# A change to a kernel

A Trainium2 kernel in raw Bass. Each change is traced through the code before it is run; then its result is given, and at the end why.

## The inputs

From the reference program:

~~~python
D_MODEL = 1024
BATCH = 1
SEQ = 512
DEPTH = 1
POOL_WIDTH = D_MODEL // 2
POOL_GROUPS = 4
POOL_GROUP_DIM = POOL_WIDTH // POOL_GROUPS
POOL_WINDOWS = (2, 4, 8, 16)
LRU_WIDTH = D_MODEL
LRU_HEADS = 16
LRU_HEAD_DIM = LRU_WIDTH // LRU_HEADS
CONV_WIDTH = 4
RG_C = 8.0
IN_COLS = POOL_WIDTH + 2 * LRU_WIDTH + 2 * D_MODEL
N_GROUPS = 4
EXP_PER_GROUP = 4
N_EXP = N_GROUPS * EXP_PER_GROUP
TOP_K = 2
D_EXPERT = D_MODEL // 2
EPS = 1e-6
GMLP_WIDTH = 512
GMLP_GROUPS = 8
GMLP_HEAD = GMLP_WIDTH // GMLP_GROUPS
CHUNK = 128
S5_WIDTH = 256
S5_GROUP_CH = 16
S5_GROUPS = S5_WIDTH // S5_GROUP_CH
S5_STATE = 64
P_TOTAL = 2 * GMLP_WIDTH + S5_WIDTH + 2 * D_MODEL
N_EXPERTS = 16
CAPACITY_FACTOR = 2
EXPERT_FF = 2048
_drawn_inputs = setup_inputs
def setup_inputs(seed=0):
    out = dict(first_inputs(seed))
    for name, value in second_inputs(seed + 1).items():
        if name != "x":
            out[name + "_2"] = value
    return out
def setup_inputs(seed=0):
    import zlib
    import numpy as np
    out = dict(_drawn_inputs(seed))
    spreads = {}
    factors = {'pool_scale': 2.757,
     'rg_b_r': 8.0,
     'rg_b_i': 8.0,
     'router_group_b': 4.047,
     'router_expert_b': 4.092,
     'norm1_g_2': 3.02,
     'b_gate_2': 8.0,
     'gmlp_ln_g_2': 5.746,
     'gmlp_ln_b_2': 5.042,
     's5_lam_re_2': 64.0,
     's5_lam_im_2': 22.321,
     's5_log_dt_2': 25.376,
     's5_b_re_2': 34.48,
     's5_b_im_2': 22.747,
     's5_c_re_2': 31.416,
     's5_c_im_2': 30.712,
     's5_b_glu_2': 24.683,
     'norm2_g_2': 3.649,
     'final_g_2': 7.57}
    for name, (base, spread) in spreads.items():
        noise = np.random.default_rng([zlib.crc32(name.encode()), seed]).standard_normal(out[name].shape)
        drawn = base * np.exp(spread * noise) if base else spread * noise
        out[name] = __import__('jax').numpy.asarray(drawn.astype(out[name].dtype))
    for name, factor in factors.items():
        out[name] = (out[name] * factor).astype(out[name].dtype)
    return out
~~~

## The kernel

This version passes the check below. Parts that the changes do not touch are left out, as marked.

~~~python
from contextlib import ExitStack
import concourse.bass as bass
from concourse import mybir
F32 = mybir.dt.float32
BF16 = mybir.dt.bfloat16
U32 = mybir.dt.uint32
ALU = mybir.AluOpType
ACT = mybir.ActivationFunctionType
AX = mybir.AxisListType
P = 128
D = 1024
T = 512
KT = D // P
NS = 4
NX = 3
FEW = 96
PAIR = 2 * FEW
CH = 4096
# ... lines 19 to 30 left out
def offsets(items):
    at, out = 0, {}
# ... lines 33 to 37 left out
O2, N2 = offsets(PK2)
O3, N3 = offsets(PK3)
OC, NC = offsets(CON)
# ... lines 41 to 46 left out
class Rms:
    def __init__(self, sems):
        self.sq, self.sa, self.ss, self.sd, self.xg, self.h = sems
class Turn:
    def __init__(self, sems, u):
        self.x, self.tx, self.ta, self.tv = sems
        self.e, self.t = 8 * u, 12 * u
def sl(i, n=T):
    return slice(i * n, (i + 1) * n)
def build(nc, A, out):
    ctx = ExitStack()
    with ctx:
        PE, AC, DV, PO, SP = nc.tensor, nc.scalar, nc.vector, nc.gpsimd, nc.sync
# ... lines 60 to 62 left out
        def sem(name):
            return ctx.enter_context(nc.semaphore(name))
        ring = sb("ring", NS * CH)
        XT = sb("XT", KT * T)
        con = sb("con", NC)
        ARN = 53100 - (NS * CH + KT * T + NC)
        AR = sb("AR", ARN)
# ... lines 70 to 76 stand in the diff
            return con[:, o:o + w]
        ident, ones, eps = cc("ident"), cc("ones"), cc("eps")
        class Area:
            def __init__(self, at):
                self.at = at
            def __call__(self, n):
                self.at += n
                assert self.at <= ARN, (self.at, ARN)
                return AR[:, self.at - n:self.at]
        s_ring = [sem(f"s_ring{i}") for i in range(NS + 4 + NX)]
        s_con, s_g1, s_p1, s_pn = sem("s_con"), sem("s_g1"), sem("s_p1"), sem("s_p2_p3")
        s_x = [sem(f"s_x{i}") for i in range(3)]
        s_xr, s_gr = sem("s_x_turned"), sem("s_gain_rows")
        s_h2d = sem("s_h2_rows")
        s_out = sem("s_out")
        s_dv, s_po = sem("s_dve_chain"), sem("s_pool_chain")
        dv, po = Count(), Count()
# ... lines 94 to 104 left out
        s_ya, s_pp, s_o = sem("pe_ya"), sem("pe_sevenths"), sem("pe_o")
        fj_g, fj_u, fj_d = sem("moe_gate"), sem("moe_up"), sem("moe_down")
        b_s, b_v, b_u, b_ga, b_ya = sem("pe2_s"), sem("pe2_v"), sem("pe2_u"), sem("pe2_ga"), sem("pe2_ya")
        b_glu, b_yb, b_o = sem("pe2_glu"), sem("pe2_yb"), sem("pe2_o")
        e_gu, e_dn = sem("pe_ec_gu"), sem("pe_ec_down")
        loads, at = [], {}
# ... lines 111 to 145 left out
        load("2gb1", kcols(win2, 2816, 512), s_pp, 182)
        load("2o0", kcols(A["w_out_2"], 0, 512), b_o, 7)
        load("2o1", kcols(A["w_out_2"], 512, 512), b_o, 8)
        n_ec = len(loads)
        for e in range(16):
            for c in range(4):
                load(f"cg{e}.{c}", runs(A["w_gate_2"][e], 256 * c, 2), e_gu, 8 * e + 2 * c + 1)
                load(f"cu{e}.{c}", runs(A["w_up_2"][e], 256 * c, 2), e_gu, 8 * e + 2 * c + 2)
            for c in range(4):
                load(f"cd{e}.{c}", runs(A["w_down_2"][e], 512 * c, 4), e_dn, 4 * e + c + 1)
        RT = 760
        X0 = 2 * KT * T
        X4 = N1 - 2560
# ... lines 159 to 172 stand in the diff
        def weights(name, k):
            n = at[name]
            return place(n)[:, 0:loads[n].width].rearrange("p (k n) -> p k n", k=k), s_ring[slot[n]], 16 * turn[n]
        def sp_load(n):
            s, x = slot[n], loads[n]
            before = [m for m in range(n) if slot[m] == s]
            if before:
                SP.wait_ge(loads[before[-1]].done, loads[before[-1]].count)
            dst = place(n)[:, 0:x.width]
            if len(x.src.shape) == 3:
                dst = dst.rearrange("p (k n) -> p k n", k=x.src.shape[1])
            SP.dma_start(dst, x.src).then_inc(s_ring[s], 16)
        def matmuls(ps, pairs):
            for i, (l, r) in enumerate(pairs):
                x = PE.matmul(ps, l, r, start=i == 0, stop=i == len(pairs) - 1)
            return x
        def cols(w, c0, rhs, nk):
            return [(w[:, k, c0:c0 + P], rhs[:, sl(k)]) for k in range(nk)]
        def idle_products(ps, n):
            for i in range(n):
                PE.matmul(ps[:, 0:384], ident, con[:, 0:384], start=True, stop=True)
        def transposes(ps, srcs):
            for i, s in enumerate(srcs):
                x = PE.transpose(ps[:, sl(i, P)], s, ident)
            return x
# ... lines 198 to 210 left out
        area = Area(0)
# ... lines 212 to 215 left out
        area = Area(X4 + CH)
        M, HT, YB = area(KT * T), area(KT * T), area(KT * T)
        x0 = area.at
        U, XC, T2, I = area(4 * 515), area(2048), area(2048), area(2048)
# ... lines 220 to 249 left out
        UP = [M[:, 528 * g:528 * g + 528] for g in range(4)]
# ... lines 251 to 254 left out
        area = Area(X4 + CH + KT * T)
# ... lines 256 to 258 left out
        g2r, gfr = gr[:, 0:D], gr[:, D:2 * D]
        assert area.at == X5
        H2K = area(4096)
# ... lines 262 to 268 left out
        XF, SQ = area(KT * T), area(D)
        FX = XF
        ss1 = area(4)
# ... lines 272 to 293 left out
        (dt, er, th, kk, sn, sh, em1, r_, co, fr_, fh, fl, nr, qq, cr, ci, r4, ta, tb_) = (
            s5[:, 16 * i:16 * i + 16] for i in range(19))
# ... lines 296 to 305 left out
        Q1, Q2 = Turn(turn_sems, 0), Turn(turn_sems, 1)
# ... lines 307 to 311 left out
        s_la, s_sp, s_pl = sem("act_lam"), sem("dve_softplus"), sem("pool_setup")
# ... lines 313 to 318 left out
        P_LG, P_SL = 4, 5
        A_GE, A_EX = 1, 2
# ... lines 321 to 462 left out
        def dve_c_scaled():
# ... lines 464 to 470 left out
            op(DV.scalar_tensor_tensor(Ci, Ci, -1.0, s2, ALU.mult, ALU.subtract))
        def act_first(p):
            AC.wait_ge(s_pp, 7 * p + 1)
            AC.activation(st_tiles(p)[0][:, 0:256], bank[st_banks(p)[0]][:, 0:256], ACT.Copy).then_inc(s_pa, 1)
        def act_pair(p, f, *bias):
            lo, hi, _ = st_tiles(p)
# ... lines 477 to 479 left out
        def act_turn(R, a, xf, ps, sq, ss):
            AC.wait_ge(R.tx, R.e + 2 * a + 1)
            AC.activation(halves(xf)[:, 0, :, a, :], ps[:, :].rearrange("p (k t) -> p k t", k=4), ACT.Copy).then_inc(R.ta, 1)
            AC.wait_ge(R.x, R.e + 2 * a + 2)
# ... lines 484 to 494 stand in the diff
        def halves(xf):
            return xf.rearrange("p (h k a t) -> p h k a t", h=2, k=4, a=4)
        def pe_turn(R, i, ps):
            PE.wait_ge(R.x, R.e + i + 1)
            transposes(ps, [XT[:, i * T + k * P:i * T + k * P + P] for k in range(4)]).then_inc(R.tx, 1)
        def act_states():
            AC.wait_ge(s_pn, 16)
            AC.activation(dt, p2("ldt"), ACT.Exp).then_inc(s_5a, 1)
# ... lines 503 to 557 left out
        def x_bank(i):
            return (73 + i) % 8
# ... lines 560 to 583 left out
        def pe_front():
# ... lines 585 to 605 left out
            def gates(half):
                for j in range(4):
                    c = 4 * half + j
                    for i, name in enumerate(("wr", "wi")):
                        t = 2 * j + i
                        if t == 0:
                            PE.wait_ge(s_pv, 25 if half else 15)
                        elif t == (0 if half else 3):
                            PE.wait_ge(s_ypo, 4)
                        elif t >= 5:
                            PE.wait_ge(s_sg, 8 * half + t - 4)
                        PE.wait_ge(s_xc, CONVED[c])
                        matmuls(bank[ri_bank(half, t)][:, :], [(p1(name, c * P, P), XC[:, sl(j)])]).then_inc(s_ri, 1)
# ... lines 619 to 719 left out
            op(DV.tensor_tensor(FX[:, 0:32], lane4, cc("iota128")[:, 0:32], ALU.mult))
            op(DV.tensor_reduce(quart, FX[:, 0:32], AX.X, ALU.add))
            op(DV.tensor_tensor(quart, cc("tok2")[:, 0:1], quart, ALU.subtract))
# ... lines 723 to 725 left out
            DV.tensor_copy(tokb[:, 0:4:2], cc("tok2")[:, 0:4:2])
            op(DV.tensor_scalar(tokb[:, 1:4:2], cc("tok2")[:, 0:4:2], 128.0, None, ALU.add))
# ... lines 728 to 766 left out
        def pair_first(p):
            r2 = bank[st_banks(p)[1]]
            lo, hi, _ = st_tiles(p)
# ... lines 770 to 794 left out
        def dve_front():
# ... lines 796 to 816 left out
            def pooled(g):
                src, d, n = UP[g], 1, 0
                DV.wait_ge(s_up, g + 1)
                while d < 2 << g:
# ... lines 821 to 823 left out
                    src, d, n = dst, 2 * d, n + 1
# ... lines 825 to 961 left out
            for p in range(6, 20):
# ... lines 963 to 979 left out
                if p == 11:
                    DV.wait_ge(s_ri, 16)
                    DV.wait_ge(s_yp, 4)
                    DV.wait_ge(s_pp, 70)
                    DV.wait_ge(s_ybo, 8)
                    h_sums(YB, STY, 4)
            DV.tensor_scalar(tri, cc("iota128"), cc("tok2")[:, 0:1], None, ALU.is_ge).then_inc(s_dv, dv())
# ... lines 987 to 990 left out
            for a in range(4):
                for i in (2 * a, 2 * a + 1):
                    DV.wait_ge(s_o, i + 1)
# ... lines 994 to 1000 stand in the diff
                             ss1.unsqueeze(2).to_broadcast([P, 4, 20]), ALU.mult).then_inc(s_dv, dv())
            DV.wait_ge(s_dv, dv.n)
            DV.tensor_tensor(LG, LG, p1("rb1").unsqueeze(1).to_broadcast([P, 4, 20]), ALU.add).then_inc(s_rv, 1)
            DV.wait_ge(s_rv, V_LG)
            dve_first_max(gl, 4, gmx, goh, gm2, cc("prio4"))
            DV.tensor_tensor(gs, gl, gmx.to_broadcast([P, 4, 4]), ALU.subtract).then_inc(s_rv, 1)
# ... lines 1007 to 1009 left out
            for g in range(4):
                DV.tensor_tensor(em[:, :, 4 * g:4 * g + 4], el[:, :, 4 * g:4 * g + 4],
                                 off[:, :, g:g + 1].to_broadcast([P, 4, 4]), ALU.add).then_inc(s_dv, dv())
# ... lines 1013 to 1020 left out
            DV.tensor_tensor(ex, v2, v1, ALU.subtract).then_inc(s_rv, 1)
# ... lines 1022 to 1052 left out
        def op(x):
            x.then_inc(s_dv, dv())
            DV.wait_ge(s_dv, dv.n)
# ... lines 1056 to 1108 left out
        area = Area(X4 + CH)
# ... lines 1110 to 1114 left out
        area = Area(X5)
        G1 = [area(D) for _ in range(4)]
        area = Area(mark)
        tok2 = area(4).bitcast(BF16)
# ... lines 1119 to 1171 left out
        def quarters(b, nk, jobs):
            for k in range(nk):
                for c, (rows, w) in enumerate(jobs):
                    yield k, c, PE.matmul(b[32 * c:32 * c + 32, :], rows(k), w(k), start=k == 0, stop=k == nk - 1,
                                          tile_position=(0, 32 * c), skip_group_check=True)
# ... lines 1177 to 1315 left out
        def dve_few():
            DV.tensor_copy(tok2, cc("tok2"))
            io = cc("iota128")[:, 1:1 + FEW].unsqueeze(1).to_broadcast([P, 2, FEW])
# ... lines 1319 to 1423 left out
        area = Area(mark)
# ... lines 1425 to 1568 left out
        area = Area(0)
# ... lines 1570 to 1584 left out
        jd = jn[:, 12 + 2 * P:13 + 2 * P]
# ... lines 1586 to 1620 left out
        def tile(name, reader, count):
            t_bank[name] = len(t_read) % 6
            t_read.append((reader, count))
# ... lines 1624 to 1655 left out
        o_order = ("o0", "o1", "o2", "o3", "x0", "x1", "o4", "o5", "x2", "x3", "l0", "o6", "x4", "x5", "l1", "l2", "o7",
                   "x6", "x7", "l3")
        for name in o_order:
            i = int(name[1:])
# ... lines 1660 to 1666 stand in the diff
            if i >= 6:
                PE.wait_ge(t_read[i - 6][0], t_read[i - 6][1])
            return bank[t_bank[name]]
        def tb(*name):
            return bank[t_bank[name if len(name) > 1 else name[0]]][:, :]
        Y5 = [bank[6], bank[7]]
        YA2 = [[bank[3], bank[4]], Y5]
# ... lines 1674 to 1681 left out
        def pe_tp():
            PE.wait_ge(k_tp, 1)
            PE.wait_ge(a_vn, 2)
            for j in range(8):
                PE.matmul(Y5[j // 4][:, sl(j % 4, P)], TP[:, j, :], S4[:, sl(j, P)], start=j % 4 == 0, stop=False,
                          skip_group_check=True)
# ... lines 1688 to 1767 left out
        a_ch, ach = sem("act_chain"), Count()
        def pe_mixer2():
# ... lines 1770 to 1811 left out
            for m in range(4):
                b = pe_bank(("sp", m))
                for a in range(4):
                    for h in range(2):
                        g = 2 * m + h
                        x = PE.matmul(b[64 * h:64 * h + 64, a * P:(a + 1) * P], VN[:, a * T + 64 * g:a * T + 64 * g + 64],
                                      p2("ws", g * P, P), start=True, stop=True, tile_position=(0, 64 * h),
                                      skip_group_check=True)
# ... lines 1820 to 1853 left out
            for p in range(20, 26):
# ... lines 1855 to 1873 left out
                elif p > 22:
# ... lines 1875 to 1877 left out
                    for n in range(*((0, 4), (4, 6), (6, 8))[p - 23]):
                        PE.wait_ge(*((a_gl2, n + 1) if n < 2 else (d_m2, n - 1)))
                        matmuls(Y5[n % 2][:, :], cols(pb, MERGED[n] * P, BB, 2)).then_inc(b_yb, 1)
            wo = [weights(f"2o{h}", 8) for h in range(2)]
            for name in o_order:
                i = int(name[1:])
                if name[0] == "o":
# ... lines 1885 to 1893 left out
                    x.then_inc(b_o, 1)
                elif name[0] == "x":
                    pe_turn(Q2, i, pe_bank(("x", i)))
                else:
                    if i == 0:
# ... lines 1899 to 1905 stand in the diff
            for i in range(8):
                AC.wait_ge(k_bt, k_b4 + i + 1)
                AC.activation(B4[:, i // 2, i % 2, :, :], tb("b4", i).rearrange("p (j c) -> p j c", j=4), ACT.Copy)\
                    .then_inc(k_b4c, 1)
            AC.activation(jd, eps, ACT.Sqrt).then_inc(a_ch, ach())
            for a in range(4):
# ... lines 1912 to 1914 left out
                AC.activation(JS[0], XT[:, sl(a, D)], ACT.Square, accum_out=js1[:, a:a + 1])
                AC.wait_ge(s_jv, V_GX2(a))
                AC.activation(JS[1], JQ[a % 2], ACT.Square, accum_out=js2[:, a:a + 1]).then_inc(s_ja, 1)
                AC.wait_ge(s_jv, V_T(a))
                AC.activation(js2[:, a:a + 1], js2[:, a:a + 1], ACT.Sqrt, bias=eps2, scale=1.0 / D).then_inc(s_ja, 1)
                AC.activation(jr1[:, a:a + 1], js1[:, a:a + 1], ACT.Sqrt, bias=eps, scale=1.0 / D).then_inc(s_ja, 1)
# ... lines 1921 to 1926 left out
                AC.activation(XT[:, sl(a, D)], JQ[a % 2], ACT.Copy, scale=jr1[:, a:a + 1]).then_inc(s_ja, 1)
# ... lines 1928 to 1963 left out
            for p in range(20, 26):
# ... lines 1965 to 1971 left out
                if p == 22:
                    for h in range(2):
                        AC.wait_ge(b_glu, h + 1)
# ... lines 1975 to 1988 stand in the diff
        def dve_join(first, second):
            def gained(a):
                second(a)
                DV.wait_ge(s_x2, a + 1)
                if a >= 2:
                    DV.wait_ge(s_ja, 5 * (a - 2) + 5)
                if a == 0:
                    DV.wait_ge(k_bt, k_b4 + 8)
                DV.tensor_tensor(JQ[a % 2], XT[:, sl(a, D)], gfr, ALU.mult).then_inc(s_jv, 1)
            first(0)
            gained(0)
# ... lines 2000 to 2019 left out
        def dve_mixer2():
# ... lines 2021 to 2039 left out
                op(DV.tensor_tensor(v, v, p2("lng"), ALU.mult))
# ... lines 2041 to 2089 left out
            for p in range(20, 26):
# ... lines 2091 to 2098 left out
                elif p == 22:
                    for h in range(2):
                        DV.wait_ge(a_gl2, h + 1)
                        DV.wait_ge(b_glu, 2)
                        DV.tensor_tensor(BB[:, sl(h)], BB[:, sl(h)], TW[h], ALU.mult).then_inc(d_bb, 1)
                else:
# ... lines 2105 to 2193 stand in the diff
                    PE.wait_ge(d_ge, n + 1)
                    PE.wait_ge(a_ye, n + 1)
                for h in range(2):
                    i = 8 * n + 2 * a + h
                    r = slice(64 * h, 64 * h + 64)
                    if n < 15:
                        if i >= 2:
                            PE.wait_ge(d_co, i - 1)
                    elif a == 0:
                        PE.wait_ge(d_co, i - 1)
                    elif a == 3:
# ... lines 2205 to 2212 stand in the diff
                for c in range(4):
                    for m, name in enumerate(("cg", "cu")):
# ... lines 2215 to 2239 stand in the diff
                for c in range(4):
                    w, s, v = weights(f"cd{n}.{c}", 4)
                    PE.wait_ge(s, v)
                    if c == 0:
                        PE.wait_ge(a_hb, 2 * n + 1)
                    elif c == 2:
                        PE.wait_ge(a_hb, 2 * n + 2)
                    for kk_ in range(4):
                        k = 4 * c + kk_
                        for h in range(2):
# ... lines 2250 to 2275 stand in the diff
                for f in range(2):
                    AC.wait_ge(e_gu, 8 * n + 8)
                    if n >= 2:
                        AC.wait_ge(e_ht, 2 * n - 2)
                    AC.activation(cHE[b][:, sl(f)], GU[f][:, :], ACT.Silu).then_inc(a_si, 1)
                for f in range(2):
                    AC.wait_ge(e_ht, 2 * n + f + 1)
                    if n >= 2:
                        AC.wait_ge(e_dn, 4 * n - 4)
                    AC.activation(cHB[b][:, 8 * f:8 * f + 8, :].rearrange("p (h s) t -> p s h t", h=2),
                                  HB[f][:, :].rearrange("p (s h t) -> p s h t", s=4, h=2), ACT.Copy).then_inc(a_hb, 1)
                AC.wait_ge(e_dn, 4 * n + 4)
# ... lines 2288 to 2371 stand in the diff
            for a in range(4):
                combine(15, a)
            DV.wait_ge(s_pn, 48)
            for a in range(4):
                inverse(a)
                DV.wait_ge(f_y, 2 * a + 1)
# ... lines 2378 to 2403 stand in the diff
                SP.wait_ge(f_y, 2 * a + 2)
                n = D if a < 3 else T
                SP.dma_start(out[0, a * P:(a + 1) * P, 0:n], XK[:, a * D:a * D + n]).then_inc(s_out, 16)
            SP.wait_ge(f_y, 9)
            SP.dma_start(out[0, 3 * P:4 * P, T:D], XK[:, 3 * D + T:4 * D]).then_inc(s_out, 16)
            SP.wait_ge(s_out, 80)
# ... lines 2410 to 2414 left out
        for e in (PE, AC, DV, PO, SP):
# ... lines 2416 to 2424 left out
        n_few, dv.n = dv.n, n_dv
# ... lines 2426 to 2430 left out
        assert dv.n == n_few
        pe_mixer2()
        act_mixer2()
        dve_mixer2()
        pool_mixer2()
        sp_mixer2()
# ... lines 2437 to 2443 stand in the diff
    def cols(v, n):
        return np.ascontiguousarray(v.reshape(n, P).T)
    def rows(v):
        return np.broadcast_to(v.reshape(1, -1), (P, v.size))
# ... lines 2448 to 2499 left out
    tok2 = np.stack([np.broadcast_to(np.arange(P, dtype=f)[:, None], (P, 4)),
# ... lines 2501 to 2522 left out
~~~

## The check

Each version is built for the chip and then run in the instruction-level simulator with its race detector on. The run must end, and the outputs must be finite and agree with the reference within bounds. A version can fail by a data race, a semaphore race, a deadlock, NaN or inf, wrong values, a read of memory that it has not written, or a refusal by the build. The simulator fills memory that was never written with NaN and refuses most reads of bytes that still belong to an earlier tile.

## Change 1, to the kernel above

~~~diff
--- before.py
+++ after.py
@@ -70,7 +70,6 @@
         bank = [ctx.enter_context(nc.psum_tensor(f"ps{i}", [P, 512], F32)) for i in range(8)]
         H2D = nc.dram_tensor("h2_rows", [T, D], F32, kind="Internal").ap()
         GAINS = nc.dram_tensor("gain_rows", [1, 2 * D], F32, kind="Internal").ap()
-        H2E = nc.dram_tensor("h2_rows_2", [T, D], F32, kind="Internal").ap()
         YD = nc.dram_tensor("y_rows", [16 * FEW, D], F32, kind="Internal").ap()
         def cc(name):
             o, w = OC[name]
@@ -159,14 +158,13 @@
         X5 = X4 + CH + KT * T + 512 + RT + 2 * D
         bufs = [ring[:, i * CH:(i + 1) * CH] for i in range(NS)] + [AR[:, o:o + CH] for o in (X4, X5)] \
             + [AR[:, X0 + i * CH:X0 + (i + 1) * CH] for i in range(NX)] + [AR[:, 0:CH]]
-        L0 = X0 + (NX + 1) * CH + 72
-        once = {4: AR[:, X0 + NX * CH:X0 + (NX + 1) * CH], 5: AR[:, KT * T:2 * KT * T], 10: AR[:, L0:L0 + CH]}
+        once = {4: AR[:, X0 + NX * CH:X0 + (NX + 1) * CH], 5: AR[:, KT * T:2 * KT * T], 10: AR[:, ARN - CH:ARN]}
         n0, n1 = at["eg0"], n_ec + 2
         slot = [0, 1, 2, 0, 1, 2, 0, 1, 0, 2, 1, 0, 2, 1]
         slot += [(3, 0, 4, 2, 1, 5)[i % 6] for i in range(at["2v"] - n0)]
         slot += [3, 0, 2, 3, 0, 2, 0, 1, 3, 2, 0, 1]
-        slot += [3, 2, 6, 7, 8, 0, 4, 5, 1, 9, 10]
-        slot += [(3, 2, 6, 7, 8, 0, 1, 9)[i % 8] for i in range(len(loads) - n_ec - 11)]
+        slot += [3, 2, 6, 7, 8, 4, 10, 0, 5, 1, 9]
+        slot += [(3, 2, 6, 7, 8, 0, 1)[i % 7] for i in range(len(loads) - n_ec - 11)]
         turn = [slot[:n + 1].count(slot[n]) for n in range(len(loads))]
         def place(n):
             return once[slot[n]] if n >= n_ec and slot[n] in once else bufs[slot[n]]
@@ -484,11 +482,12 @@
             AC.activation(sq, XT[:, sl(a, D)], ACT.Square, accum_out=ss[:, a:a + 1]).then_inc(R.ta, 1)
             AC.wait_ge(R.ta, R.t + 3 * a + 2)
             AC.activation(ss[:, a:a + 1], ss[:, a:a + 1], ACT.Sqrt, bias=eps, scale=1.0 / D).then_inc(R.ta, 1)
-        def dve_turn(R, a, xf, ps, ss, rows, g):
+        def dve_turn(R, a, xf, ps, ss):
             DV.wait_ge(R.tx, R.e + 2 * a + 2)
             DV.tensor_copy(halves(xf)[:, 1, :, a, :], ps[:, :].rearrange("p (k t) -> p k t", k=4)).then_inc(R.tv, 1)
             DV.wait_ge(R.ta, R.t + 3 * a + 3)
             DV.reciprocal(ss[:, a:a + 1], ss[:, a:a + 1]).then_inc(R.tv, 1)
+        def dve_rows(R, a, ss, rows, g):
             DV.wait_ge(R.tv, R.t + 3 * a + 2)
             DV.scalar_tensor_tensor(rows, XT[:, sl(a, D)], ss[:, a:a + 1], g, ALU.mult, ALU.mult)\
                 .then_inc(R.tv, 1)
@@ -994,7 +993,8 @@
                     DV.tensor_tensor(XT[:, sl(i)], XT[:, sl(i)], bank[x_bank(i)][:, :], ALU.add).then_inc(Q1.x, 1)
                 if a == 0:
                     dve_states()
-                dve_turn(Q1, a, XF, bank[x_bank(2 * a + 1)], ss1, H2K[:, sl(a, D)], g2r)
+                dve_turn(Q1, a, XF, bank[x_bank(2 * a + 1)], ss1)
+                dve_rows(Q1, a, ss1, H2K[:, sl(a, D)], g2r)
             DV.wait_ge(s_rp, P_LG)
             DV.wait_ge(Q1.tv, 12)
             DV.tensor_tensor(LG, bank[x_bank(0)][:, 0:80].rearrange("p (a n) -> p a n", a=4),
@@ -1660,7 +1660,7 @@
             if name[0] == "o":
                 tile(("o", i), Q2.x, Q2.e + i + 1)
             elif name[0] == "x":
-                tile(("x", i), *((Q2.tv, Q2.t + 3 * (i // 2) + 1) if i % 2 else (Q2.ta, Q2.t + 3 * (i // 2) + 1)))
+                tile(("x", i), *((Q2.tv, Q2.t + 2 * (i // 2) + 1) if i % 2 else (Q2.ta, Q2.t + 3 * (i // 2) + 1)))
         t_at = {name: i for i, name in enumerate(x for x in t_bank if x[0] not in "vs" or x[0] == "v" and x[1] > 1)}
         def pe_bank(name):
             i = t_at[name]
@@ -1899,7 +1899,7 @@
                         PE.wait_ge(a_y5, 2)
                         PE.wait_ge(d_rw, 2)
                     PE.wait_ge(Q2.ta, Q2.t + 3 * i + 1)
-                    PE.wait_ge(Q2.tv, Q2.t + 3 * i + 1)
+                    PE.wait_ge(Q2.tv, Q2.t + 2 * i + 1)
                     matmuls(Y5[0][:, 16 * i:16 * i + 16], [(XF2[:, k * T + i * P:k * T + i * P + P], rw_[:, k, :])
                                                            for k in range(KT)]).then_inc(s_rp, 1)
         def act_mixer2():
@@ -1975,14 +1975,9 @@
                         AC.wait_ge(d_m, 8)
                         AC.activation(TW[h], Y5[h][:, :], ACT.Sigmoid, bias=p2("bglu", h, 1)).then_inc(a_gl2, 1)
             for a in range(4):
-                if a >= 2:
-                    AC.wait_ge(s_h2d, 64 + 16 * a)
-                act_turn(Q2, a, XF2, tb("x", 2 * a), HK[a % 2], ss)
-                AC.wait_ge(Q2.tv, Q2.t + 3 * a + 3)
-                if a == 3:
-                    AC.wait_ge(a_ch, ach.n)
-                    AC.activation(jd, eps, ACT.Exp).then_inc(a_ch, ach())
-                AC.dma_start(H2E[a * P:(a + 1) * P, :], HK[a % 2]).then_inc(s_h2d, 16)
+                act_turn(Q2, a, XF2, tb("x", 2 * a), JK, ss)
+            AC.wait_ge(a_ch, ach.n)
+            AC.activation(jd, eps, ACT.Exp).then_inc(a_ch, ach())
         def pool_mixer2():
             PO.wait_ge(s_x2, 4)
             PO.iota(tau, [[4, 128]], base=0, channel_multiplier=0, allow_small_or_imprecise_dtypes=True).then_inc(s_pl, 1)
@@ -2105,89 +2100,101 @@
                     DV.wait_ge(s_pa, pa_pair(p, 1))
                     for n in range(*((0, 4), (4, 6), (6, 8))[p - 23]):
                         merged(n)
-            DV.wait_ge(s_pn, 32)
+            DV.tensor_scalar(tri2, cc("iota128"), cc("tok2")[:, 0:1], None, ALU.is_ge)
+            DV.memset(one2, 1.0).then_inc(s_dv, dv())
             for a in range(4):
                 for i in (2 * a, 2 * a + 1):
                     DV.wait_ge(b_o, i + 1)
                     DV.tensor_tensor(XT[:, sl(i)], XT[:, sl(i)], tb("o", i), ALU.add).then_inc(Q2.x, 1)
-                dve_turn(Q2, a, XF2, tb("x", 2 * a + 1), ss, HK[a % 2], gn)
+                dve_turn(Q2, a, XF2, tb("x", 2 * a + 1), ss)
         def sp_mixer2():
             for n in range(at["2pa"], n1):
                 if n == at["2glu"]:
                     SP.wait_ge(k_y, 2)
                 if n == at["2gb1"]:
                     SP.wait_ge(s_pp, 154)
-                    SP.dma_start(gn, A["pk3"][:, 0:D]).then_inc(s_pn, 16)
+                    SP.dma_start(g22d.rearrange("p (c k) -> p c k", c=4),
+                                 A["pk3"][0:1, 0:D].rearrange("o (c p k) -> p (o c) k", c=4, k=2),
+                                 allow_slow_non_contiguous=True).then_inc(s_pn, 16)
                 sp_load(n)
             SP.wait_ge(d_m2, 8)
             SP.wait_ge(b_yb, 8)
-            for n in range(n1, n1 + NX):
+            SP.wait_ge(s_pp, 182)
+            for n in range(n1, n1 + NX + 2):
                 sp_load(n)
-            sp_load(n_ec + 6)
         XF2 = H2
         XK = XT
+        YS = AR[:, 0:KT * T]
         area = Area(KT * T)
         cYE, cGE = [area(512) for _ in range(2)], [area(512) for _ in range(2)]
         assert area.at <= X0
         h0 = X0 + NX * CH
         area = Area(h0 + CH)
         ss = area(4)
-        lg = area(64).rearrange("p (a n) -> p a n", a=4)
+        lg = area(64)
+        scores = lg.rearrange("p (a n) -> p a n", a=4)
         q4 = area(4).rearrange("p (a n) -> p a n", a=4)
-        assert area.at == L0
-        gn = area(D)
-        scr, wk = area(512), area(512)
-        XG2_1, XS_1 = area(D), area(D)
-        assert area.at == L0 + CH
-        gat, ixf, ixu = area(64), area(64), area(64)
-        idd, gts, idp = area(16), area(16), area(8)
-        tau2 = area(512)
-        XG2, XS = [area(D), XG2_1], [area(D), XS_1]
-        HK = [XG2[0], XS[0]]
-        gatb, ixb, first_ = (scr[:, 256 + 64 * i:320 + 64 * i] for i in range(3))
+        slots, g22d = area(64).rearrange("p (a n) -> p a n", a=4), area(8)
+        JK = area(D)
+        XS = [JK[:, 512 * i:512 * i + 512].rearrange("p (k s) -> p k s", k=8) for i in range(2)]
+        SEL = [area(256).rearrange("p (a s) -> p a s", a=4) for _ in range(2)]
+        GS = area(512).rearrange("p (a h s) -> p a h s", a=4, h=2)
+        tri2, one2 = area(64).bitcast(BF16), area(64).bitcast(BF16)
+        marks = area(64).bitcast(BF16).rearrange("p (a n) -> p a n", a=4)
+        last_, idle_ = area(1), area(1)
+        assert area.at <= ARN - N2
+        area.at = ARN - N2 + O2["lng"][0]
+        places_ = area(128).rearrange("p (a n) -> p a n", a=4)
+        gat, gatb = area(64), area(64)
+        wk = area(256)
+        assert area.at <= ARN - CH
+        gn = AR[:, ARN - CH:ARN - CH + D]
         area = Area(h0)
         cHE = [area(1024) for _ in range(2)]
         cHB = [area(1024).rearrange("p (f t) -> p f t", t=64) for _ in range(2)]
         GU, DN, TR, CO = bank[0:4], bank[4], bank[5], bank[6:8]
         HB = (TR, CO[1])
-        s_xe = [sem(f"s_xe{i}") for i in range(2)]
         s_cp, s_ca, s_cv = s_rp, s_ra, sem("dve_choice")
-        P2_LG, P2_SC, P2_IP, P2_ID = P_SL + 4, P_SL + 5, P_SL + 6, P_SL + 7
-        A2_LG, A2_SC = A_EX + 1, A_EX + 2
-        V2_LG, V2_PR, V2_SC, V2_IF, V2_IP, V2_ID = 1, 2, 3, 4, 5, 7
-        e_tx, a_xs, d_ge, a_si, d_he, e_ht, a_hb, a_ye, e_co, d_co = (
-            sem("pe_xs"), sem("act_xs"), sem("dve_ge"), sem("act_silu2"), sem("dve_he2"), sem("pe_ht2"),
+        P2_LG, P2_SC, P2_TH, P2_PS = P_SL + 4, P_SL + 5, P_SL + 6, P_SL + 7
+        A2_LG = A_EX + 1
+        V2_LG, V2_PR, V2_TH, V2_MK = 1, 2, 3, 4
+        e_tx, d_xs, d_ge, a_si, d_he, e_ht, a_hb, a_ye, e_co, d_co = (
+            sem("pe_xs"), sem("dve_xs"), sem("dve_ge"), sem("act_silu2"), sem("dve_he2"), sem("pe_ht2"),
             sem("act_hb2"), sem("act_ye2"), sem("pe_combine"), sem("dve_combine"))
+        d_sel, d_gs, e_gt, d_y = sem("dve_sel"), sem("dve_gs"), sem("pe_gates"), sem("dve_y_added")
         f_sd, f_y = sem("act_last_norm"), sem("dve_last_norm")
-        def xs_bank(j, h):
-            return CO[1] if j == 0 and h else TR
+        def gone(e):
+            return e + 2
         def co_bank(i):
             return CO[i % 2] if i < 120 else bank[(6, 7, 0, 1, 2, 3)[i % 8 % 6]]
         def pe_choice():
             PE.wait_ge(s_cv, V2_PR)
-            for a in range(4):
-                x = PE.transpose(Y5[1 - a // 2][0:16, sl(a % 2, P)], lg[:, a, :], ident)
+            for i in range(2):
+                x = PE.transpose(Y5[1][0:48, sl(i, P)], lg[:, 16 * i:16 * i + 48], ident)
             x.then_inc(s_cp, 1)
-            idle_products(DN, 14)
-            PE.wait_ge(s_cv, V2_IF)
-            for h in range(2):
-                x = PE.matmul(bank[3][64 * h:64 * h + 64, 0:8], ixf[0:16, 0:64], ident[0:16, h:16:2], start=True, stop=True,
-                              tile_position=(0, 64 * h), skip_group_check=True)
+            idle_products(DN, 9)
+            PE.wait_ge(s_cv, V2_TH)
+            PE.transpose(bank[3][:, 0:16], last_[0:16, 0:1].to_broadcast([16, P]), ident[0:16, 0:16]).then_inc(s_cp, 1)
+            idle_products(DN, 1)
+            PE.wait_ge(s_cv, V2_MK)
+            pos = bank[2][:, 0:128].rearrange("p (a n) -> p a n", a=4)
+            for t in range(4):
+                PE.matmul(pos[:, t, :], tri2, marks[:, t, :], start=t == 0, stop=False, skip_group_check=True)
+                if t < 3:
+                    PE.matmul(pos[:, t + 1:4, :], one2, marks[:, t:t + 1, :].to_broadcast([P, 3 - t, 32]), start=False,
+                              stop=False, skip_group_check=True)
+                x = PE.matmul(pos[:, :, 16:32], one2, marks[:, t:t + 1, 0:16].to_broadcast([P, 4, 16]), start=False,
+                              stop=t == 3, skip_group_check=True)
             x.then_inc(s_cp, 1)
-            for h in range(2):
-                for c, l in ((0, ixf), (16, gat)):
-                    x = PE.matmul(bank[2][64 * h:64 * h + 64, c:c + 16], l[0:16, 0:64], ident[0:16, 0:16], start=True,
-                                  stop=True, tile_position=(0, 64 * h), skip_group_check=True)
-            x.then_inc(s_cp, 1)
-            def rows(j):
-                PE.wait_ge(s_xe[j % 2], 16 * (j // 2 + 1))
-                for h in range(2):
-                    if j:
-                        if h == 0:
-                            PE.wait_ge(a_hb, 4 * j - 4 if j > 1 else 2)
-                        PE.wait_ge(a_xs, 2 * j + h)
-                    transposes(xs_bank(j, h), [XG2[j % 2][:, 256 * c + k:256 * c + 256:2] for c in (2 * h, 2 * h + 1) for k in range(2)])\
-                        .then_inc(e_tx, 1)
+            def rows(e):
+                PE.wait_ge(d_sel, e + 1)
+                for k in range(KT):
+                    c = 256 * (k // 2) + k % 2
+                    b = CO[1][:, 64 * k - 256:64 * k - 192] if e == 0 and k > 3 else TR[:, 64 * k:64 * k + 64]
+                    x = matmuls(b, [(XT[:, a * D + c:a * D + c + 255:2], SEL[e % 2][:, a, :]) for a in range(4)])
+                    if e == 0 and k == 3:
+                        x.then_inc(e_tx, 1)
+                x.then_inc(e_tx, 1)
             def combine(n, a):
                 b = n % 2
                 if a == 0:
@@ -2205,8 +2212,6 @@
                         PE.wait_ge(d_co, i - 5)
                     PE.matmul(co_bank(i)[:, :], cGE[b][r, a * P:(a + 1) * P], cYE[b][r, :], start=True, stop=True,
                               tile_position=(64 * h, 0)).then_inc(e_co, 1)
-            PE.wait_ge(s_cv, V2_ID)
-            idle_products(DN, 7)
             rows(0)
             for n in range(16):
                 b = n % 2
@@ -2215,25 +2220,28 @@
                         w, s, v = weights(f"{name}{n}.{c}", 2)
                         PE.wait_ge(s, v)
                         if c == 0 and m == 0:
-                            PE.wait_ge(a_xs, 2 * (n // 2) + 2)
+                            PE.wait_ge(d_xs, gone(n) if n else 1)
                             if n:
                                 PE.wait_ge(d_he, 2 * n)
+                        elif n == 0 and c == 2 and m == 0:
+                            PE.wait_ge(d_xs, 2)
                         for kk_ in range(2):
                             k = 2 * c + kk_
                             for f in range(4):
                                 x = PE.matmul(GU[2 * m + f // 2][64 * (f % 2):64 * (f % 2) + 64, :],
-                                              XS[n // 2 % 2][:, k * P + 64 * b:k * P + 64 * b + 64],
+                                              XS[b][:, k, :],
                                               w[:, kk_, f * 512:(f + 1) * 512], start=k == 0, stop=k == 7,
                                               tile_position=(0, 64 * (f % 2)), skip_group_check=True)
                         x.then_inc(e_gu, 1)
                     if n:
                         combine(n - 1, c)
-                    if c == 1 and (n == 1 or b == 0 and 0 < n < 14):
-                        rows(n // 2 + 1)
+                    if c == 1 and n < 15:
+                        PE.wait_ge(*((d_ge, n) if n else (d_xs, 1)))
+                        rows(n + 1)
                 for f in range(2):
                     PE.wait_ge(d_he, 2 * n + f + 1)
                     if f == 0:
-                        PE.wait_ge(a_xs, 2 * min(n // 2 + 2, 8) if n else 2)
+                        PE.wait_ge(*((d_xs, gone(n + 1)) if n < 15 else (d_ge, n)))
                     elif n:
                         PE.wait_ge(d_co, 8 * n)
                     transposes(HB[f], [cHE[b][:, f * T + s:f * T + T:4] for s in range(4)]).then_inc(e_ht, 1)
@@ -2250,26 +2258,17 @@
                             x = PE.matmul(DN[64 * h:64 * h + 64, :], cHB[b][:, k, :], w[:, kk_, h * 512:(h + 1) * 512],
                                           start=k == 0, stop=k == 15, tile_position=(0, 64 * h), skip_group_check=True)
                     x.then_inc(e_dn, 1)
+                    if c == 0:
+                        PE.wait_ge(d_gs, n + 1)
+                        transposes(TR, [GS[:, a, :, :].rearrange("p h s -> p (h s)") for a in range(4)]).then_inc(e_gt, 1)
             for a in range(4):
                 combine(15, a)
         def act_choice():
             AC.wait_ge(s_cv, V2_LG)
             AC.activation(lg, lg, ACT.Exp).then_inc(s_ca, 1)
-            AC.wait_ge(s_cp, P2_SC)
-            AC.activation(scr[32:48, 0:256], Y5[0][0:16, 0:256], ACT.Copy).then_inc(s_ca, 1)
-            def rows(j):
-                for h in range(2):
-                    AC.wait_ge(e_tx, 2 * j + h + 1)
-                    if h == 0 and j >= 2:
-                        AC.wait_ge(e_gu, 8 * (2 * j - 2))
-                    AC.activation(XS[j % 2][:, sl(h)], xs_bank(j, h)[:, :], ACT.Copy).then_inc(a_xs, 1)
-            rows(0)
-            AC.activation(q4[:, 1, :], eps, ACT.Silu)
-            AC.wait_ge(s_h2d, 128)
+            AC.activation(idle_, eps, ACT.Silu)
             for n in range(16):
                 b = n % 2
-                if n == 1 or b == 0 and 0 < n < 14:
-                    rows(n // 2 + 1)
                 if n == 2:
                     AC.wait_ge(e_dn, 4)
                     AC.dma_start(gn, A["pk3"][:, D:2 * D]).then_inc(s_pn, 16)
@@ -2288,84 +2287,109 @@
                 if n >= 2:
                     AC.wait_ge(e_co, 8 * n - 8)
                 AC.activation(cYE[b], DN[:, :], ACT.Copy).then_inc(a_ye, 1)
-            AC.activation(q4[:, 0, :], eps, ACT.Sqrt)
+            AC.activation(idle_, eps, ACT.Sqrt)
             for a in range(4):
                 AC.wait_ge(d_co, 8 * 15 + 2 * a + 2)
                 if a >= 1:
                     AC.wait_ge(f_sd, 2 * a - 1)
-                AC.activation(XS[a % 2], XK[:, sl(a, D)], ACT.Square, accum_out=ss[:, a:a + 1]).then_inc(f_sd, 1)
+                AC.activation(JK, XK[:, sl(a, D)], ACT.Square, accum_out=ss[:, a:a + 1]).then_inc(f_sd, 1)
                 AC.wait_ge(f_sd, 2 * a + 1)
                 AC.activation(ss[:, a:a + 1], ss[:, a:a + 1], ACT.Sqrt, bias=eps, scale=1.0 / D).then_inc(f_sd, 1)
         def dve_choice():
-            DV.memset(scr[0:64, 0:256], 0.0)
             DV.wait_ge(s_cp, P2_LG)
-            DV.wait_ge(Q2.tv, Q2.t + 12)
-            DV.tensor_tensor(lg, Y5[0][:, 0:64].rearrange("p (a n) -> p a n", a=4),
+            DV.wait_ge(Q2.tv, Q2.t + 8)
+            DV.tensor_tensor(scores, Y5[0][:, 0:64].rearrange("p (a n) -> p a n", a=4),
                              ss.unsqueeze(2).to_broadcast([P, 4, 16]), ALU.mult).then_inc(s_dv, dv())
             DV.wait_ge(s_dv, dv.n)
-            DV.tensor_reduce(q4[:, :, 0], lg, AX.X, ALU.max).then_inc(s_dv, dv())
-            DV.wait_ge(s_dv, dv.n)
-            DV.tensor_tensor(lg, lg, q4.to_broadcast([P, 4, 16]), ALU.subtract).then_inc(s_cv, 1)
+            DV.tensor_reduce(q4[:, :, 0], scores, AX.X, ALU.max).then_inc(s_dv, dv())
+            DV.wait_ge(s_dv, dv.n)
+            DV.tensor_tensor(scores, scores, q4.to_broadcast([P, 4, 16]), ALU.subtract).then_inc(s_cv, 1)
             DV.wait_ge(s_ca, A2_LG)
-            DV.tensor_reduce(q4[:, :, 0], lg, AX.X, ALU.add).then_inc(s_dv, dv())
+            DV.tensor_reduce(q4[:, :, 0], scores, AX.X, ALU.add).then_inc(s_dv, dv())
             DV.wait_ge(s_dv, dv.n)
             DV.reciprocal(q4, q4).then_inc(s_dv, dv())
             DV.wait_ge(s_dv, dv.n)
-            DV.tensor_tensor(lg, lg, q4.to_broadcast([P, 4, 16]), ALU.mult).then_inc(s_cv, 1)
+            DV.tensor_tensor(scores, scores, q4.to_broadcast([P, 4, 16]), ALU.mult).then_inc(s_cv, 1)
             DV.wait_ge(s_cp, P2_SC)
-            DV.tensor_copy(scr[0:16, 0:256], Y5[1][0:16, 0:256]).then_inc(s_cv, 1)
-            DV.wait_ge(s_cv, V2_SC)
-            DV.wait_ge(s_ca, A2_SC)
-            src = scr
+            src = Y5[1]
             for n in range(8):
                 g8 = gat[0:48, sl(n, 8)]
                 DV.max(g8, src[0:48, 0:256]).then_inc(s_dv, dv())
                 DV.wait_ge(s_dv, dv.n)
-                DV.max_index(ixu[0:48, sl(n, 8)].bitcast(U32), g8, src[0:48, 0:256]).then_inc(s_dv, dv())
                 if n < 7:
-                    DV.match_replace(wk[0:48, 0:256], g8, src[0:48, 0:256], -1.0).then_inc(s_dv, dv())
-                DV.wait_ge(s_dv, dv.n)
+                    op(DV.match_replace(wk[0:48, 0:256], g8, src[0:48, 0:256], -1.0))
                 src = wk
-            ga_, gb_, ia_, ib_, m_ = gat[0:16, :], gatb[0:16, :], ixf[0:16, :], ixb[0:16, :], first_[0:16, :]
-            DV.tensor_copy(gb_, gat[32:48, ::-1])
-            DV.tensor_copy(ia_, ixu.bitcast(U32)[0:16, :])
-            DV.tensor_scalar(ib_, ixu.bitcast(U32)[32:48, ::-1], 256.0, None, ALU.add).then_inc(s_dv, dv())
-            DV.wait_ge(s_dv, dv.n)
-            DV.tensor_tensor(m_, ga_, gb_, ALU.is_ge)
-            DV.tensor_tensor(ia_, ia_, ib_, ALU.subtract).then_inc(s_dv, dv())
-            DV.wait_ge(s_dv, dv.n)
-            DV.tensor_tensor(ia_, ia_, m_, ALU.mult)
-            DV.tensor_tensor(ga_, ga_, gb_, ALU.max).then_inc(s_dv, dv())
-            DV.wait_ge(s_dv, dv.n)
-            DV.tensor_tensor(ia_, ia_, ib_, ALU.add).then_inc(s_cv, 1)
-            DV.wait_ge(s_cp, P2_IP)
-            DV.tensor_copy(idp.bitcast(U32), bank[3][:, 0:8]).then_inc(s_cv, 1)
-            DV.wait_ge(s_cp, P2_ID)
-            DV.tensor_copy(idd, bank[2][:, 0:16]).then_inc(s_cv, 1)
-            DV.tensor_copy(gts, bank[2][:, 16:32]).then_inc(s_cv, 1)
-            DV.wait_ge(s_cv, V2_ID)
-            DV.wait_ge(s_pl, 8)
+            ga_, gb_ = gat[0:16, :], gatb[0:16, :]
+            op(DV.tensor_copy(gb_, gat[32:48, ::-1]))
+            op(DV.tensor_tensor(ga_, ga_, gb_, ALU.max))
+            DV.tensor_reduce(last_[0:16, :], ga_, AX.X, ALU.min).then_inc(s_cv, 1)
+            DV.wait_ge(s_cp, P2_TH)
+            th16 = bank[3][:, 0:16].unsqueeze(1).to_broadcast([P, 4, 16])
+            DV.tensor_tensor(marks[:, :, 0:16], scores, th16, ALU.is_gt)
+            DV.tensor_tensor(marks[:, :, 16:32], scores, th16, ALU.is_equal).then_inc(s_cv, 1)
+            DV.wait_ge(s_cp, P2_PS)
+            DV.wait_ge(s_cv, V2_MK)
+            op(DV.tensor_tensor(places_, bank[2][:, 0:128].rearrange("p (a n) -> p a n", a=4), marks, ALU.mult))
+            op(DV.tensor_tensor(slots, places_[:, :, 0:16], places_[:, :, 16:32], ALU.add))
+            io = cc("iota128")[:, 1:65]
+            def sel(e):
+                if e > 1:
+                    DV.wait_ge(e_tx, gone(e - 2))
+                for a in range(4):
+                    x = DV.tensor_scalar(SEL[e % 2][:, a, :], io, slots[:, a, e:e + 1], ss[:, a:a + 1], ALU.is_equal, ALU.mult)
+                x.then_inc(d_sel, 1)
+            def gates(n):
+                if n:
+                    DV.wait_ge(e_gt, n)
+                for a in range(4):
+                    x = DV.tensor_scalar(GS[:, a, :, :], io.unsqueeze(1).to_broadcast([P, 2, 64]), slots[:, a, n:n + 1],
+                                         scores[:, a, n:n + 1], ALU.is_equal, ALU.mult)
+                x.then_inc(d_gs, 1)
+            def gained(e, k0, k1, ps):
+                DV.tensor_tensor(XS[e % 2][:, k0:k1, :], ps[:, 0:64 * (k1 - k0)].rearrange("p (k s) -> p k s", s=64),
+                                 g22d[:, k0:k1].unsqueeze(2).to_broadcast([P, k1 - k0, 64]), ALU.mult).then_inc(d_xs, 1)
             def combine(n, a):
                 for h in range(2):
                     i = 8 * n + 2 * a + h
                     o = a * D + h * T
                     DV.wait_ge(e_co, i + 1)
-                    if n:
-                        DV.wait_ge(d_co, i - 7)
-                    DV.tensor_tensor(XK[:, o:o + T], XK[:, o:o + T], co_bank(i)[:, :], ALU.add).then_inc(d_co, 1)
+                    if n == 0:
+                        DV.tensor_copy(YS[:, o:o + T], co_bank(i)[:, :]).then_inc(d_co, 1)
+                        continue
+                    DV.wait_ge(*((d_y, a + 1) if n == 14 else (d_co, i - 7)))
+                    y = (YS if n < 14 else XK)[:, o:o + T]
+                    DV.tensor_tensor(y, y, co_bank(i)[:, :], ALU.add).then_inc(d_co, 1)
+            sel(0)
+            sel(1)
+            DV.wait_ge(s_pn, 32)
+            for h in range(2):
+                DV.wait_ge(e_tx, h + 1)
+                gained(0, 4 * h, 4 * h + 4, (TR, CO[1])[h])
             for n in range(16):
                 b = n % 2
-                if n >= 2:
-                    DV.wait_ge(e_co, 8 * n - 8)
-                elif n == 0:
-                    DV.wait_ge(e_gu, 8)
-                DV.tensor_scalar(cGE[b], tau2, idd[:, n:n + 1], gts[:, n:n + 1], ALU.is_equal, ALU.mult).then_inc(d_ge, 1)
-                if n:
-                    for a in range(4):
+                gates(n)
+                for a in range(4):
+                    if n:
                         combine(n - 1, a)
+                    if a == 1 and n < 15:
+                        DV.wait_ge(e_tx, gone(n + 1))
+                        if n:
+                            DV.wait_ge(e_gu, 8 * n)
+                        gained(n + 1, 0, 8, TR)
                 for f in range(2):
                     DV.wait_ge(a_si, 2 * n + f + 1)
                     DV.tensor_tensor(cHE[b][:, sl(f)], cHE[b][:, sl(f)], GU[2 + f][:, :], ALU.mult).then_inc(d_he, 1)
+                if n < 14:
+                    sel(n + 2)
+                DV.wait_ge(e_gt, n + 1)
+                if n > 1:
+                    DV.wait_ge(e_co, 8 * n - 8)
+                DV.tensor_copy(cGE[b], TR[:, :]).then_inc(d_ge, 1)
+                if n == 14:
+                    DV.wait_ge(e_tx, gone(15))
+                    for a in range(4):
+                        DV.wait_ge(d_co, 8 * 13 + 2 * a + 2)
+                        DV.tensor_tensor(XK[:, sl(a, D)], XK[:, sl(a, D)], YS[:, sl(a, D)], ALU.add).then_inc(d_y, 1)
             def inverse(a):
                 DV.wait_ge(f_sd, 2 * a + 2)
                 DV.reciprocal(ss[:, a:a + 1], ss[:, a:a + 1]).then_inc(f_y, 1)
@@ -2378,26 +2402,12 @@
                 for o, n in ((0, D),) if a < 3 else ((0, T), (T, T)):
                     x = XK[:, a * D + o:a * D + o + n]
                     DV.scalar_tensor_tensor(x, x, ss[:, a:a + 1], gn[:, o:o + n], ALU.mult, ALU.mult).then_inc(f_y, 1)
-        def pool_choice():
-            PO.wait_ge(s_cv, V2_LG)
-            PO.iota(tau2, [[1, 512]], base=0, channel_multiplier=0, allow_small_or_imprecise_dtypes=True).then_inc(s_pl, 1)
-            PO.wait_ge(s_cv, V2_IP)
-            PO.wait_ge(s_h2d, 128)
-            for j in range(8):
-                if j == 1:
-                    PO.wait_ge(e_dn, 3)
-                elif j:
-                    PO.wait_ge(e_tx, 2 * j - 2)
-                PO.indirect_dma_start(XG2[j % 2], None, H2E, bass.IndirectOffsetOnAxis(idp[:, j:j + 1].bitcast(U32), 0))\
-                    .then_inc(s_xe[j % 2], 16)
         def sp_choice():
-            sp_load(n_ec + 5)
+            sp_load(n_ec + 7)
+            SP.wait_ge(b_o, 8)
             sp_load(n_ec + 8)
-            SP.wait_ge(b_o, 8)
-            sp_load(n_ec + 7)
+            sp_load(n_ec + 9)
             SP.wait_ge(s_cp, P2_LG)
-            sp_load(n_ec + 9)
-            SP.wait_ge(s_xe[0], 16)
             for n in range(n_ec + 10, len(loads)):
                 sp_load(n)
             for a in range(4):
@@ -2437,7 +2447,6 @@
         pe_choice()
         act_choice()
         dve_choice()
-        pool_choice()
         sp_choice()
 def lay_out(x):
     import numpy as np
~~~

### Trace

1. The hunks, in order.
- H2E goes from the DRAM tensors.
- `once[10]` moves to `AR[:, ARN - CH:ARN]`; slot order becomes 3,2,6,7,8,4,10,0,5,1,9, then a cycle of seven without slot 9.
- `dve_turn` is split, with `dve_rows` for Q1 only, so Q2.tv gets 2 counts per a; the x and l waits follow.
- `act_mixer2`: JK replaces HK and the row DMAs go.
- `dve_mixer2`: tri2 and one2 are written and a wait on s_pn moves. `sp_mixer2`: g22d replaces gn, and five loads follow the new `SP.wait_ge(s_pp, 182)`.
- Layout: YS, slots, g22d, JK/XS, SEL, GS, marks, places_, gat, wk, gn; new semaphores.
- `pe_choice`, `act_choice` and `dve_choice`: threshold, ranks, selection by matmul, gates by transpose, and sums in YS.
- `pool_choice` goes; `sp_choice` is reordered.

2. Q2 counts. Q2.t = 12, and Q1 still makes 3 per a through `dve_rows`, hence 12. For a=0, Q2's copy gives 13 and the reciprocal 14; a=3 gives 19 and 20. The x tile waits `Q2.t + 2 * (i // 2) + 1`: 13 for i=1, 19 for i=7. `dve_choice` waits 20. These agree.

3. Ranking. `lg[:, 16 * i:16 * i + 48]` transposed for i=0,1 puts a=0,1 on rows 0-15 and a=2,3 on rows 32-47 of bank 7; rows 16-31 are written too. Eight rounds of `DV.max` give 64 sorted values per half. The max against `gat[32:48, ::-1]` holds the best 64, and its min is the 64th value. Only copies touch the values, so `is_equal` against `scores` is exact. s_cv runs 1,2,3,4 and s_cp +5,+6,+7, each with one increment. `last_` is spread by a transpose of [16,128] into [128,16], a legal shape.

4. Do the position matmuls lose sums? t=0 starts in bank 2 on all quadrants, columns 0-31. The next, with start False, finds columns 32-127 clear and overwrites; the third adds to columns 16-31 of each block, all set. By the Trainium skill's PSUM page, a write without `first_mm` adds where the bit is set and overwrites where clear, so nothing is cleared midway. Ties get the count of greater tokens plus their own rank, so slots 1 to 64 are unique, and `io` from `iota128[:, 1:65]` matches them. Later ties miss every slot. tri2 and one2 precede V2_MK on the Vector queue, and PE waits for V2_MK.

5. Gather. `XT[:, a * D + c:a * D + c + 255:2]` has 128 columns: channels 256(k//2) + k%2 + 2p. g22d has c, p, k with the same index, and the weights use `runs(..., 256 * c, 2)` as before. SEL carries ss, so XS is x·rs·g, the row the DRAM gather used to return. Both scalars of `sel` are fp32 pointers. g22d is awaited by s_pn 32. The source rearrange merges a size-1 `o` with c; that is an open point of the builder, though the shapes [128,4,2] agree.

6. Selection trips. e_tx is 2 after rows(0), 3 after rows(1), 17 after rows(15), so `gone(e)` = e+2. d_xs is 2 after expert 0, then one each, 17 at last. n=0: gates at c=0 wait d_xs 1, c=2 waits 2; rows(1) waits d_xs 1, so TR is free, while the Vector engine may still read bank 7. n=7: rows(8) waits d_sel 9, given by sel(8) in Vector trip 6, and d_ge 7, given at the end of trip 6. gained(8) waits e_tx 10 and e_gu 56, so XS[0] of expert 6 is free. n=15: no rows; the TR transposes wait d_ge 15. No count is beyond reach.

7. Does TR (bank 5) collide among its three uses? In trip n: rows(n+1) is read by gained, d_xs n+3; HB[0] is written after that wait; ACT reads it and gives a_hb 2n+1; PE waits that at down c=0, then transposes GS into TR; the copy to cGE gives d_ge n+1; rows(n+2) waits d_ge n+1. Each hand-over has its wait. HB[1] on bank 7 in trip 0 follows the f=0 wait d_xs 3, after gained(0) read it; later trips use d_co 8n.

8. Is there a cycle at the end of Vector trip n? It waits e_gt n+1, which needs a_hb 2n+1 and d_gs n+1. d_gs came at the trip's start; a_hb needs e_ht, and e_ht needs d_he and d_xs n+3, both earlier in the same Vector trip. For cGE it also waits e_co 8n-8, combine(n-2), issued during PE trip n-1. PE combine(n, 0) in trip n+1 needs d_ge n+1 and a_ye n+1, neither behind it. The chain runs forward.

9. Sums. combine(0) copies into YS; 1 to 13 add there after d_co i-7. At n=14, after e_tx 17, the loop waits d_co 8·13+2a+2 = 106 to 112 and adds YS to XK. combine(14) waits d_y a+1; combine(15) waits d_co. So XT stays unmodified through rows(15), and all sixteen experts are summed once.

10. Weights sharing bytes. n_ec+5 is cu0.2 in slot 4, under cHE and cHB, written after e_gu 8. n_ec+6 is cg0.3 in slot 10; gn comes there after e_dn 4. n_ec+8 is cd0.0 at 4096-8191, over cYE and cGE: cGE waits e_gt 1, issued after the c=0 products, and cYE waits e_dn 4. n_ec+10 is cd0.2 at 0-4095, over YS: the first YS write waits e_co 1, after all down products. The Trainium skill's TensorE page has MATMULs complete in program order, so each closes. Slot 0 waits `2o0` (b_o 7), slot 1 b_o 8; no load waits on a later one.

11. Early writes in the tail. Slot 10 now loads after d_m2 8, b_yb 8 and s_pp 182, over the tail of the second constants. Is anything there still read, such as `rw_` for the l products? Where `rw_` lies is left out. The old HK was written over much of that range during the turn, before all l products, which argues for free bytes there but does not cover the whole range. The offset of `lng` and the other constants are left out too. places_ to wk stop at ARN - CH by assertion, so gn and slot 10 do not touch them.

12. Space. From h0+CH = 24576: 72, 64, 8, 1024, 512, 512, 192, 2 end at 26962 words, checked against ARN - N2. N2 and NC are left out, so that total cannot be closed. g22d at 24712 lies inside the old gn, loaded at the same s_pp 154, so those bytes were free. tri2 and one2 at 26768 are new at their time, their earlier tenants unseen.

13. JK holds both XS buffers. Q2's squares end before the Vector engine passes ta 3a+3, and XS comes later; the last squares follow d_co 122, after every gate product on PE. ss is overwritten by ACT then too, long after the last `sel`. The removed s_h2d and s_xe waits leave with their DMAs.

14. Weighing. No printed line yields a fault. The riskiest new access is GS transposed into TR, beneath HB and the gathered rows; it is closed by `PE.wait_ge(a_hb, 2 * n + 1)` before it and `PE.wait_ge(*((d_ge, n) if n else (d_xs, 1)))` after. What remains is the early slot 10 load over unseen constants, a possible race, and the layout assertions. The forecast is a pass.

Verdict before the run: it passes the check (chance of passing: 75 in 100).

### Result

The version passed the check. It also gave the right result on a Trainium2 chip.

## Why change 1 passed

A near version failed with a data race:

~~~text
RaceCondition: Single-core race (core 0)
WRITE(AR) without proper synchronization with prior op WRITE(AR) which is Activation instruction #363, but this WRITE is only synchronized with Activation instructions through #362.
Prior Instruction I-12395 : ACT Activation out=[dt.float32@AR_set+24645:[[32191, 128], [1, 1]]] in=[dt.float32@con_set+384:[[429, 128], [1, 1]], 0, 1, 0] func=ActivationFunctionType.Silu 
Current Instruction I-12656 : DVE TensorReduce wait:S[act_router]>=3 out=[dt.float32@AR_set+24644:[[32191, 128], [1, 4]]] in=[dt.float32@AR_set+24580:[[32191, 128], [16, 4], [1, 16]]] op=AluOpType.add axis=AxisListType.X  update:S[s_dve_chain]++1
~~~

From that version to this one:

~~~diff
--- before.py
+++ after.py
@@ -2142,5 +2142,5 @@
         tri2, one2 = area(64).bitcast(BF16), area(64).bitcast(BF16)
         marks = area(64).bitcast(BF16).rearrange("p (a n) -> p a n", a=4)
-        last_ = area(1)
+        last_, idle_ = area(1), area(1)
         assert area.at <= ARN - N2
         area.at = ARN - N2 + O2["lng"][0]
@@ -2267,5 +2267,5 @@
             AC.wait_ge(s_cv, V2_LG)
             AC.activation(lg, lg, ACT.Exp).then_inc(s_ca, 1)
-            AC.activation(q4[:, 1, :], eps, ACT.Silu)
+            AC.activation(idle_, eps, ACT.Silu)
             for n in range(16):
                 b = n % 2
@@ -2288,5 +2288,5 @@
                     AC.wait_ge(e_co, 8 * n - 8)
                 AC.activation(cYE[b], DN[:, :], ACT.Copy).then_inc(a_ye, 1)
-            AC.activation(q4[:, 0, :], eps, ACT.Sqrt)
+            AC.activation(idle_, eps, ACT.Sqrt)
             for a in range(4):
                 AC.wait_ge(d_co, 8 * 15 + 2 * a + 2)
~~~

The easiest place to break was the dummy activation that only warms the table. The change removes `AC.wait_ge(s_cp, P2_SC)` and `rows(0)` from `act_choice`, so the Silu now directly follows the Exp, and it increments no semaphore. In the passing version it writes `idle_`, a word of its own that only the scalar engine writes and no printed line reads.

The near version still wrote `q4[:, 1, :]`, at AR word 24645. The message names the pair: Activation #363, the Silu, and the Vector sum `DV.tensor_reduce(q4[:, :, 0], scores, AX.X, ALU.add)`, which writes words 24644 to 24647. That sum waits for act_router at 3, `A2_LG`, which the Exp meets; hence "only synchronized with Activation instructions through #362". Nothing ordered the Silu, so it could land on the sum of token tile 1. That effect on a chip was not run.

Before the change the same Silu was safe: `P2_SC` comes from PE after `V2_PR`, the increment of the last instruction that reads `q4`. The deciding rule comes from the message: a wait covers the other engine only up to the instruction whose increment meets it.

The trace in hindsight. The forecast was right. The decisive hand-overs in steps 6 to 10 hold: d_xs and e_tx both end at 17, and d_co 106 to 112 is right. What the trace lacks is `idle_`: step 1 does not list the moved Silu, step 12 only counts its word, and the removed ACT wait on `P2_SC` is never weighed, so the hazard the near version hit was not closed. Steps 11 and 12 rest on left-out lines. The pass settles the slot 10 load for the simulator and the layout assertions for the build, and the step 5 rearrange was accepted. The possible race named in step 14 was not reported in the passing version.

To carry over. When a change removes waits in front of a dummy activation, check who else uses its output bytes; a wait met by the instruction before it does not cover it.
